# Transformer layer: GLU convolution, sliding-window attention, gated feed-forward and embedding gate

A Trainium2 kernel in raw Bass, and a series of changes to it. Each change is traced through the code, then its result is given.

The kernel runs one layer over 2048 tokens in four chunks of 512, each engine looping over them with its own instruction stream (the GPSIMD engine by pairs of weight blocks). The sync engine streams 122 weight blocks per chunk into two staging slots; the scalar engine rounds each block to `w_hi`, the GPSIMD engine forms the remainder `w_lo`, and the tensor engine adds three products per tile in the eight PSUM banks. The vector engine does most depthwise taps, rotary products, softmax scaling, norms and residuals, while the scalar engine does squares, exponentials, sigmoids and most copies out of PSUM. Counting semaphores order the engines: most thresholds are the chunk index times the increments per chunk, plus a position, plus a start offset where slots begin free. State that crosses chunks, such as `conv_halo` and the first columns of `k_dup`, stays in SBUF.

## The inputs

The reference program's inputs, by name, type and shape:

~~~text
x: float32 [1, 2048, 1024]
p: float32 [1, 1, 2048, 256]
positions: int32 [1, 2048]
g_pre_mix: float32 [1, 1024]
w_in: float32 [1, 1024, 3840]
conv_dw_w: float32 [1, 31, 512]
conv_dw_b: float32 [1, 512]
conv_ln_g: float32 [1, 512]
conv_ln_b: float32 [1, 512]
w_conv_out: float32 [1, 512, 1024]
attn_sinks: float32 [1, 8]
w_attn_out: float32 [1, 512, 1024]
w_out: float32 [1, 1024, 1024]
g_post_mix: float32 [1, 1024]
g_pre_ffn: float32 [1, 1024]
w_up: float32 [1, 1024, 5632]
ffn_dw_w: float32 [1, 3, 2816]
ffn_dw_b: float32 [1, 2816]
w_down: float32 [1, 2816, 1024]
g_post_ffn: float32 [1, 1024]
w_ple: float32 [1, 256, 1024]
w_ple_gate: float32 [1, 1024, 1024]
~~~

## The kernel

This version passes the check below. Parts that the changes do not touch are left out, as marked.

~~~python
from contextlib import ExitStack
import numpy as np
import concourse.bass as bass
from concourse import mybir
F32 = mybir.dt.float32
F32R = mybir.dt.float32r
I32 = mybir.dt.int32
ALU = mybir.AluOpType
ACT = mybir.ActivationFunctionType
AX = mybir.AxisListType
ds = bass.ds
P = 128
D = 1024
SEQ = 2048
T = 512
CHUNKS = SEQ // T
TT = T // P
KD_ = D // P
CONV = 512
NC = CONV // P
TAPS = 31
HALO = TAPS - 1
EARLY = 15
LATE = TAPS - EARLY
TAPS_A, TAPS_B = 6, 10
HEADS = 8
HD = 64
PAIRS = HEADS // 2
CH = 64
SUB = T // CH
FF = 2816
NF = FF // P
F1 = 16
F2 = NF - F1
PLE = 256
NP = PLE // P
EPS = 1e-6
SCALE = HD ** -0.5
SLOTS = 2
B_GLU = 0
B_QKV = B_GLU + 2 * NC
B_GA = B_QKV + PAIRS + 2
B_MRG = B_GA + KD_
B_WO = B_MRG + 2 * KD_
# ... lines 45 to 48 left out
B_WP = B_DN2 + F2 * KD_ // 8
B_PG = B_WP + NP * KD_ // 8
NB = B_PG + KD_
assert NB == 122 and all(b % 2 == 0 for b in (B_QKV, B_GA, B_MRG, B_WO, B_UP1, B_DN1, B_UP2, B_DN2, B_WP, B_PG, NB))
COLS = {}
def _col(name, n):
    COLS[name] = sum(w for _, w in COLS.values()), n
# ... lines 56 to 59 left out
NCOL = sum(w for _, w in COLS.values())
N_X, N_LN, N_POST, N_PRE, N_PF = range(5)
NORMS = 5
Q_LN, Q_POST, Q_PRE, Q_PF = 0, NC, NC + KD_, NC + 2 * KD_
NQ = NC + 3 * KD_
TWO_PI = 2 * np.pi
# ... lines 66 to 68 left out
MAGIC = 1.5 * 2 ** 23
PI_IN = 3.1415925
def build_kernel(nc, x, p, positions, weights, columns, identity, out):
    with ExitStack() as ctx:
        top = [(nc.sbuf_base + 63) // 64 * 64]
        def region(nbytes):
            at = top[0]
            top[0] += (nbytes + 63) // 64 * 64
            assert top[0] <= nc.sbuf_usable_end, top[0]
            return at
        def sb(name, shape, dt, at=None):
            n = 4 * int(np.prod(shape[1:]))
            return nc.alloc_sbuf_tensor_at(name, shape, dt, offset=region(n) if at is None else at)
        K = 1024
# ... lines 83 to 159 left out
        ps = ctx.enter_context(nc.psum_tensor("ps", [P, 8, T], F32))
        SMALL, BC = 6, 7
        XT_BANK = 2
        QK_BANK = 2, 3, 0, 1, 4
        V_BANK = 5
        GA_BANK = 2
        SC = 0
        PV = 6
        GB_BANK, CV_BANK, AT_BANK = (0, 2), (1, 3), (4, 5)
        WO_BANK = 0, 1, 2, 3, 4, 5, 0, 1
        DN1_BANK = 4
        DN2_BANK = 4, 5, 0, 1
        PLE_BANK = 2, 3, 4, 5, 0, 1, 2, 3
        PG_BANK = 4, 5, 0, 1, 2, 3, 4, 5
        OT_BANK = 6, 7, 0, 1
        def column(name, i=0):
            first, n = COLS[name]
            return col[:, ds(first + i, 1)] if not isinstance(i, int) else col[:, first + i:first + i + 1]
        def column_range(name):
            first, n = COLS[name]
            return col[:, first:first + n]
        def four(ap):
            return ap.rearrange("p (t n) -> p t n", t=TT)
        def sem(name):
            return ctx.enter_context(nc.semaphore(name))
# ... lines 185 to 216 left out
        SETUPS = 7
        block = ctx.enter_context(nc.Block())
        @block.sync
        def _(sp):
            sp.dma_start(col[:, :], columns).then_inc(const_loaded, 16)
            sp.dma_start(ident[:, :], identity).then_inc(const_loaded, 16)
            def load_x(token):
                sp.dma_start(x_rows[:, :, :], x[ds(token, T), :].rearrange("(t p) d -> p t d", p=P)).then_inc(x_loaded, 16)
                sp.dma_start(pos_i[:, :], positions[0:1, ds(token, T)].broadcast_to([P, T])).then_inc(pos_loaded, 16)
            load_x(0)
            with sp.Fori(0, CHUNKS) as c:
                def load_blocks(first, count):
                    with sp.Fori(0, count // 2) as i:
                        for par in range(2):
                            sp.wait_ge(w_lo_ready, c * NB + 2 * i + (first + par + 1))
                            sp.dma_start(w_stage[:, par].rearrange("p k n -> p (k n)"),
                                         weights[2 * i + (first + par)]).then_inc(w_loaded[par], 16)
                load_blocks(0, B_UP1)
                sp.wait_ge(c_lo, c * NC + NC)
                sp.dma_start(p_rows[:, :, :], p[ds(c * T, T), :].rearrange("(t p) d -> p t d", p=P)).then_inc(p_loaded, 16)
                load_blocks(B_UP1, NB - B_UP1)
                load_x(((c + 1) & (CHUNKS - 1)) * T)
        @block.gpsimd
        def _(pool):
            pool.sem_inc(w_lo_ready, SLOTS)
            with pool.Fori(0, CHUNKS * NB // 2) as i:
                for par in range(2):
                    pool.wait_ge(w_hi_ready, 2 * i + (par + 1))
                    nc.gpsimd.tensor_tensor(w_lo[:, par], w_stage[:, par], w_hi[:, par].bitcast(F32),
                                            ALU.subtract).then_inc(w_lo_ready, 1)
        @block.scalar
        def _(act):
# ... lines 249 to 256 left out
            act.wait_ge(setup, SETUPS)
            def x_square(c, t):
                if t == 0:
                    act.wait_ge(x_loaded, c * 16 + 16)
                copy(junk[:, :], x_rows[:, t], ACT.Square, accum_out=x_ss[:, t:t + 1]).then_inc(x_squared, 1)
                act.wait_ge(x_squared, c * TT + t + 1)
            def root(src, count):
                copy(n_root[:, :], src, ACT.Sqrt, bias=column("eps"), scale=1.0 / count).then_inc(root_ready, 1)
# ... lines 265 to 267 left out
            with act.Fori(0, CHUNKS) as c:
                def split(half, par):
                    act.wait_ge(block_done, c * NB + 2 * half + (par + 1))
                    act.wait_ge(w_loaded[par], (c * (NB // 2) + half + 1) * 16)
                    copy(w_hi[:, par], w_stage[:, par], ACT.Copy).then_inc(w_hi_ready, 1)
                def split_block(b):
                    split(b // 2, b % 2)
                def done(b):
                    act.wait_ge(block_done, c * NB + b + (1 + SLOTS))
                def square(q, src, slot):
                    act.wait_ge(ss_added, c * NQ + q + 1)
                    copy(sq[:, slot], src, ACT.Square).then_inc(sq_ready, 1)
# ... lines 280 to 285 left out
                def u_tiles(i):
                    for n in range(2):
                        act.wait_ge(ut_ready, c * KD_ + 2 * i + (n + 1))
                        copy(u_hi[:, 2 * i + n], u_tmp[:, n], ACT.Copy).then_inc(u_hi_ready, 1)
# ... lines 290 to 321 left out
                def attend_q(i):
                    for s in range(2):
                        now = ds(2 * CH * i + CH * s, CH)
                        copy(q_diag[0:CH, s, :, 0:CH], qT[0:CH, :, now], ACT.Copy)
                        copy(q_diag[CH:P, s, :, CH:P], qT[CH:P, :, now], ACT.Copy).then_inc(q_diag_ready, 1)
# ... lines 327 to 337 left out
                def attend_exp(i):
                    for s in range(2):
                        act.wait_ge(sm_ready, c * SUB + 2 * i + (s + 1))
                        for a in range(PAIRS):
                            copy(prob[:, s, a], ps[:, SC + s, P * a:P * a + P], ACT.Exp, bias=s_neg[:, s, a:a + 1],
                                 scale=SCALE, accum_out=s_den[:, s, a:a + 1])
                        copy(s_sinke[:, s], s_sink[:, s], ACT.Exp).then_inc(exp_done, 1)
# ... lines 345 to 372 left out
                def gate_b_tile(i, n):
                    act.wait_ge(merged, c * KD_ + 2 * i + (n + 1))
                    copy(gate_b[:, n], ps[:, GB_BANK[n]], ACT.Sigmoid).then_inc(gate_b_ready, 1)
                def centred_square(j):
                    act.wait_ge(ln_centred, c * NC + j + 1)
                    square(Q_LN + j, conv_acc[:, j], j % 2)
# ... lines 379 to 398 left out
                def merge_y(i):
                    for n in range(2):
                        act.wait_ge(yt_ready, c * KD_ + 2 * i + (n + 1))
                        copy(y_hi[:, 2 * i + n], y_tmp[:, n], ACT.Copy).then_inc(y_hi_ready, 1)
# ... lines 403 to 417 left out
                def out_projection(j):
                    done(B_WO + max(j, 3))
                    square(Q_POST + j, ps[:, WO_BANK[j]], j % 2)
                    copy(acc[:, j], ps[:, WO_BANK[j]], ACT.Copy).then_inc(y2_out, 1)
                for b in range(2, 6):
                    split_block(B_WO + b)
                act.wait_ge(merged, c * KD_ + (KD_ + 2))
                out_projection(0)
                out_projection(1)
# ... lines 427 to 438 left out
                def mid_tiles(i):
                    for n in range(2):
                        act.wait_ge(ss_added, c * NQ + Q_PRE + 2 * i + (n + 1))
                        act.wait_ge(h_mid, c * KD_ + 2 * i + (n + 1))
                        copy(y_hi[:, 2 * i + n], h[:, 2 * i + n], ACT.Identity, bias=0.0,
                             scale=column("g_pre_ffn", 2 * i + n)).then_inc(u2_hi, 1)
                        copy(sq[:, n], h[:, 2 * i + n], ACT.Square).then_inc(sq_ready, 1)
                with act.Fori(0, 2) as i:
# ... lines 447 to 457 left out
                def up(i, n, first_block, first_tile, splits=True):
# ... lines 459 to 462 left out
                    copy(g_conv[:, n], g_in[:, n, 0:T], ACT.Identity, bias=column("ffn_b", 2 * i + (first_tile + n)),
                         scale=column("ffn_w", 6 * i + 3 * (first_tile + n))).then_inc(tap0_ready, 1)
                    if splits:
                        split(first_block // 2 + 2 * i + (n + 1), 1)
# ... lines 467 to 499 left out
                for j in range(6):
                    if j == 0:
                        split(B_WP // 2 + 1, 0)
                    done(B_WP + j // 4)
                    copy(ple[:, j], ps[:, PLE_BANK[j]], ACT.Copy).then_inc(ple_out, 1)
                def h3_tiles(i):
                    for n in range(2):
                        act.wait_ge(h3_mid, c * KD_ + 2 * i + (n + 1))
                        copy(y_hi[:, 2 * i + n], h[:, 2 * i + n], ACT.Copy).then_inc(h3_hi, 1)
                split(B_PG // 2, 1)
                with act.Fori(0, 2) as i:
                    h3_tiles(i)
                split(B_PG // 2 + 1, 0)
                h3_tiles(2)
                split(B_PG // 2 + 1, 1)
                h3_tiles(3)
                for j in range(6, KD_):
                    copy(ple[:, j], ps[:, PLE_BANK[j]], ACT.Copy).then_inc(ple_out, 1)
                def ple_gate(j):
                    done(B_PG + max(j, 3))
                    act.wait_ge(out_ready, c * KD_ + j + 1)
                    copy(ple_sg[:, j % 2], ps[:, PG_BANK[j]], ACT.Sigmoid).then_inc(ple_sig, 1)
                def out_rows(f):
                    act.wait_ge(ot_done, c * KD_ + f + 1)
                    copy(ple[:, f], ps[:, OT_BANK[f % 4]], ACT.Copy).then_inc(os_out, 1)
                    act.wait_ge(os_out, c * KD_ + f + 5)
                    act.dma_start(out[ds(c * T, T), P * f:P * f + P].rearrange("(t p) d -> p t d", p=P),
                                  four(ple[:, f])).then_inc(out_stored, 16)
# ... lines 528 to 533 left out
                ple_gate(3)
                split(B_PG // 2 + 3, 1)
                ple_gate(4)
                out_rows(0)
                ple_gate(5)
                out_rows(1)
                ple_gate(6)
                out_rows(2)
                out_rows(3)
                ple_gate(7)
                for t in range(TT):
                    x_square(c + 1, t)
                    out_rows(4 + t)
                root(x_ss[:, :], D)
            act.wait_ge(out_stored, (CHUNKS + 1) * 16 * KD_)
        @block.tensor
        def _(pe):
            pe.sem_inc(block_done, SLOTS)
            pe.wait_ge(const_loaded, 32)
            pe.wait_ge(setup, SETUPS)
            with pe.Fori(0, CHUNKS) as c:
                def ready(b):
                    pe.wait_ge(w_lo_ready, c * NB + b + (1 + SLOTS))
                def product(bank, par, kk, hi, lo, start, stop):
                    nc.tensor.matmul(bank, w_hi[:, par, kk], hi, start=start, stop=False)
                    nc.tensor.matmul(bank, w_hi[:, par, kk], lo, start=False, stop=False)
                    return nc.tensor.matmul(bank, w_lo[:, par, kk], hi, start=False, stop=stop)
                def full_block(b, par, bank, hi, lo, between=None):
                    ready(b)
                    for k in range(8):
                        if k == 4 and between is not None:
                            between()
                        last = product(ps[:, bank], par, k, hi[:, k], lo[:, k], k == 0, k == 7)
                    last.then_inc(block_done, 1)
                def four_by_tile(b, banks, hi, lo, hi_there, lo_there):
                    for k in range(8):
                        if k % 2 == 0:
                            ready(b + k // 2)
                        pe.wait_ge(hi_there, c * KD_ + (k + 1))
                        par, first = k // 2 % 2, k % 2 * 4
                        for o in range(4):
                            nc.tensor.matmul(ps[:, banks[o]], w_hi[:, par, first + o], hi[:, k], start=(k == 0), stop=False)
                            nc.tensor.matmul(ps[:, banks[o]], w_lo[:, par, first + o], hi[:, k], start=False, stop=False)
                        pe.wait_ge(lo_there, c * KD_ + (k + 1))
                        for o in range(4):
                            last = nc.tensor.matmul(ps[:, banks[o]], w_hi[:, par, first + o], lo[:, k], start=False,
                                                    stop=(k == 7))
                        if k % 2 == 1:
                            last.then_inc(block_done, 1)
                def token_sums(n, q_end):
                    pe.wait_ge(ss_added, c * NQ + (q_end + 2))
                    for t in range(TT):
                        last = nc.tensor.matmul(ps[:, SMALL, t:t + 1], ssum[:, P * t:P * t + P], ones[:, 0:1],
                                                start=True, stop=True)
                    last.then_inc(ssum_done, 1)
                def spread(n):
                    pe.wait_ge(diag_ready, c * NORMS + (n + 1))
                    nc.tensor.matmul(ps[:, BC], ones[:, :], diag[:, :, :].rearrange("p t n -> p (t n)"),
                                     start=True, stop=True).then_inc(bc_ready, 1)
                pe.wait_ge(x_loaded, c * 16 + 16)
                pe.wait_ge(ple_sig, c * KD_ + 2)
                for f in range(KD_):
                    if f >= 4:
                        pe.wait_ge(h_loaded, c * KD_ + f - 3)
                    for t in range(TT):
                        last = nc.tensor.transpose(ps[:, XT_BANK + f % 4, P * t:P * t + P], x_rows[:, t, P * f:P * f + P], ident[:, :])
                    last.then_inc(xt_done, 1)
                pe.wait_ge(os_out, c * KD_ + 4)
                spread(N_X)
                pe.wait_ge(h_loaded, c * KD_ + KD_)
                four_by_tile(B_GLU, (0, 1, 2, 3), u_hi, u_lo, u_hi_ready, u_ready)
                for b in range(4, 8):
                    full_block(B_GLU + b, b % 2, b, u_hi, u_lo)
                for j in range(PAIRS + 1):
                    glu_tile = QK_BANK[j] // 2
                    pe.wait_ge(glu_done, c * NC + (glu_tile + 3))
                    full_block(B_QKV + j, j % 2, QK_BANK[j], u_hi, u_lo)
                ready(B_QKV + PAIRS + 1)
# ... lines 612 to 619 left out
                def scores(i):
                    for s in range(2):
                        pe.wait_ge(q_diag_ready, c * SUB + 2 * i + (s + 1))
                        for a in range(PAIRS):
                            lhs = q_diag[:, s, a]
# ... lines 625 to 634 left out
                def attend(i, more):
# ... lines 636 to 641 left out
                    for s in range(2):
                        pe.wait_ge(pn_ready, c * SUB + 2 * i + (s + 1))
                        pe.wait_ge(ao_lo, c * SUB + 2 * i + (s + 1))
                        for a in range(PAIRS):
                            last = nc.tensor.transpose(ps[:, PV + s, P * a:P * a + P], prob[:, s, a], ident[:, :])
# ... lines 647 to 649 left out
                    for s in range(2):
                        pe.wait_ge(pt_ready, c * SUB + 2 * i + (s + 1))
                        pe.wait_ge(v_cur_ready, c * SUB + 2 * i + (s + 1))
                        for a in range(PAIRS):
                            last = nc.tensor.matmul(ps[:, PV + s, P * a:P * a + P],
# ... lines 655 to 661 left out
                def attention_outs(i, b, par):
                    ready(b)
                    for n in range(2):
                        pe.wait_ge(merged, c * KD_ + 2 * i + (n + 1))
                        for k in range(NC):
                            last = product(ps[:, AT_BANK[n]], par, NC * n + k, ca_hi[:, NC + k], ca_lo[:, NC + k],
                                           k == 0, k == NC - 1)
                    last.then_inc(block_done, 1)
                def conv_outs(i, b, par):
                    ready(b)
                    pe.wait_ge(merged, c * KD_ + 2 * i + 2)
                    for k in range(NC):
                        pe.wait_ge(c_lo, c * NC + (k + 1))
                        for n in range(2):
                            last = product(ps[:, CV_BANK[n]], par, 2 * k + n, ca_hi[:, k], ca_lo[:, k], k == 0, k == NC - 1)
                    last.then_inc(block_done, 1)
                def conv_mean():
                    pe.wait_ge(ao_lo, c * SUB + (SUB + 2))
                    pe.wait_ge(ln_summed, c * (NC - 1) + NC - 1)
                    nc.tensor.matmul(ps[:, BC], ones[:, :], ssum[:, :], start=True, stop=True).then_inc(mean_ready, 1)
# ... lines 682 to 685 left out
                token_sums(N_LN, Q_LN + NC)
                pe.wait_ge(gate_b_ready, c * KD_ + 1)
                full_block(B_MRG + 3, 1, GB_BANK[0], u_hi, u_lo, between=lambda: spread(N_LN))
                conv_outs(0, B_MRG + 4, 0)
                pe.wait_ge(gate_b_ready, c * KD_ + 2)
                full_block(B_MRG + 5, 1, GB_BANK[1], u_hi, u_lo)
                attention_outs(1, B_MRG + 6, 0)
                conv_outs(1, B_MRG + 7, 1)
                with pe.Fori(2, KD_ // 2) as i:
                    for n in range(2):
                        pe.wait_ge(gate_b_ready, c * KD_ + 2 * i + (n - 1))
                        full_block(B_MRG + 4 * i + n, n, GB_BANK[n], u_hi, u_lo)
                    attention_outs(i, B_MRG + 4 * i + 2, 0)
                    conv_outs(i, B_MRG + 4 * i + 3, 1)
                pe.wait_ge(merged, c * KD_ + (KD_ + 0))
                pe.wait_ge(part_a_ready, c * KD_ + KD_)
                four_by_tile(B_WO, WO_BANK[0:4], y_hi, y_lo, y_hi_ready, y_lo_ready)
                pe.wait_ge(merged, c * KD_ + (KD_ + 2))
                for j in range(4, KD_):
                    if j >= 6:
                        pe.wait_ge(y2_out, c * KD_ + (j - 6 + 1 + 4))
                    full_block(B_WO + j, j % 2, WO_BANK[j], y_hi, y_lo)
                token_sums(N_POST, Q_POST + KD_)
                spread(N_POST)
                pe.wait_ge(y2_out, c * KD_ + (KD_ + 4))
                four_by_tile(B_UP1, (0, 1, 2, 3), y_hi, y_lo, u2_hi, u2_lo)
                token_sums(N_PRE, Q_PRE + KD_)
                full_block(B_UP1 + 4, 0, 4, y_hi, y_lo, between=lambda: spread(N_PRE))
                full_block(B_UP1 + 5, 1, 5, y_hi, y_lo)
                def up_pair(i, n, first_block, first_tile):
                    pe.wait_ge(val_read, c * NF + 2 * i + (first_tile + n + 1))
                    for half in range(2):
                        full_block(first_block + 4 * i + 2 * n + half, half, 2 * n + half, y_hi, y_lo)
# ... lines 719 to 800 left out
        def _(dve):
            V = nc.vector
# ... lines 803 to 807 left out
            V.memset(v_even[:, :, :], 0.0).then_inc(setup, 1)
            V.memset(conv_halo[:, :, :], 0.0).then_inc(setup, 1)
            V.memset(ffn_halo[:, :, :], 0.0).then_inc(setup, 1)
            V.memset(s_den[:, :, :], 0.0).then_inc(setup, 1)
            dve.wait_ge(const_loaded, 32)
            dve.wait_ge(setup, SETUPS)
            def norm(c, n, src, count):
                at = (c * NORMS + n) * 6
                dve.wait_ge(root_ready, c * NORMS + (n + 1))
                V.tensor_scalar(n_var[:, :], src, 1.0 / count, EPS, ALU.mult, ALU.add).then_inc(norm_step, 1)
                V.reciprocal(n_r[:, :], n_root[:, :]).then_inc(norm_step, 1)
                dve.wait_ge(norm_step, at + 2)
                V.tensor_tensor(n_t[:, :], n_r[:, :], n_r[:, :], ALU.mult).then_inc(norm_step, 1)
                dve.wait_ge(norm_step, at + 3)
                V.tensor_tensor(n_t[:, :], n_t[:, :], n_var[:, :], ALU.mult).then_inc(norm_step, 1)
                dve.wait_ge(norm_step, at + 4)
                V.tensor_scalar(n_t[:, :], n_t[:, :], -0.5, 1.5, ALU.mult, ALU.add).then_inc(norm_step, 1)
                dve.wait_ge(norm_step, at + 5)
                V.tensor_tensor(n_r[:, :], n_r[:, :], n_t[:, :], ALU.mult).then_inc(norm_step, 1)
                dve.wait_ge(norm_step, at + 6)
                V.tensor_tensor(diag[:, :, :], ident[:, :].unsqueeze(1).broadcast_to([P, TT, P]),
                                n_r[:, :].unsqueeze(2).broadcast_to([P, TT, P]), ALU.mult).then_inc(diag_ready, 1)
            def angles(c):
                dve.wait_ge(pos_loaded, c * 16 + 16)
                step = [0]
                def trig_link(ins):
                    step[0] += 1
                    ins.then_inc(trig_step, 1)
                    dve.wait_ge(trig_step, c * 14 + step[0])
                trig_link(V.tensor_copy(angle[:, :], pos_i[:, :]))
                trig_link(V.tensor_scalar(angle[:, :], angle[:, :], column("inv_freq"), None, ALU.mult))
                for s in range(2):
                    r = trig[:, s]
                    trig_link(V.tensor_scalar(turns[:, :], angle[:, :], float(1 / TWO_PI), 0.25 * s, ALU.mult, ALU.add))
                    trig_link(V.tensor_scalar(turns[:, :], turns[:, :], MAGIC, -MAGIC, ALU.add, ALU.add))
                    trig_link(V.scalar_tensor_tensor(r, turns[:, :], -C1, angle[:, :], ALU.mult, ALU.add))
                    trig_link(V.scalar_tensor_tensor(r, turns[:, :], -C2, r, ALU.mult, ALU.add))
                    trig_link(V.scalar_tensor_tensor(r, turns[:, :], -C3, r, ALU.mult, ALU.add))
                    trig_link(V.tensor_scalar(r, r, s * np.pi / 2, PI_IN, ALU.add, ALU.min))
                    V.tensor_scalar(r, r, -PI_IN, None, ALU.max).then_inc(trig_ready, 1)
                assert step[0] == 14
            angles(0)
            norm(0, N_X, x_ss[:, :], D)
            with dve.Fori(0, CHUNKS) as c:
                def done(b):
                    dve.wait_ge(block_done, c * NB + b + (1 + SLOTS))
                def zero_sum(which):
                    V.memset(ssum[:, :], 0.0).then_inc(ss_zeroed, 1)
                def add_square(q, slot, which):
                    dve.wait_ge(ss_zeroed, c * 4 + (which + 1))
                    dve.wait_ge(sq_ready, c * NQ + q + 1)
                    dve.wait_ge(ss_added, c * NQ + q + 2)
                    V.tensor_tensor(ssum[:, :], ssum[:, :], sq[:, slot], ALU.add).then_inc(ss_added, 1)
                dve.wait_ge(bc_ready, c * NORMS + N_X + 1)
                for j in range(KD_ + 1):
                    if j < KD_:
                        dve.wait_ge(h_loaded, c * KD_ + j + 1)
                        if j >= 2:
                            dve.wait_ge(u_ready, c * KD_ + j - 1)
                        V.scalar_tensor_tensor(u_tmp[:, j % 2], h[:, j], column("g_pre_mix", j), ps[:, BC],
                                               ALU.mult, ALU.mult).then_inc(ut_ready, 1)
                    if j >= 1:
                        dve.wait_ge(u_hi_ready, c * KD_ + j)
                        V.tensor_tensor(u_lo[:, j - 1], u_tmp[:, (j - 1) % 2], u_hi[:, j - 1].bitcast(F32),
                                        ALU.subtract).then_inc(u_ready, 1)
                def tap(j, t, count):
                    src = conv_in[:, ds(j, 1), t:t + T].rearrange("p o t -> p (o t)")
                    dst = conv_acc[:, ds(j, 1)].rearrange("p o t -> p (o t)")
                    if t == 0:
                        V.tensor_scalar(dst, src, column("conv_w", j * TAPS), column("conv_b", j),
                                        ALU.mult, ALU.add).then_inc(conv_tap, 1)
                    else:
                        dve.wait_ge(conv_tap, c * (NC * TAPS) + count)
                        V.scalar_tensor_tensor(dst, src, column("conv_w", j * TAPS + t), dst, ALU.mult,
                                               ALU.add).then_inc(conv_tap, 1)
                dve.wait_ge(glu_sig, c * NC + 1)
                V.tensor_copy(conv_in[:, :, 0:HALO], conv_halo[:, :, :]).then_inc(halo_in, 1)
                with dve.Fori(0, NC // 2) as i:
                    dve.wait_ge(halo_in, c + 1)
                    for n in range(2):
                        dve.wait_ge(glu_sig, c * NC + 2 * i + (n + 1))
                        V.tensor_tensor(conv_in[:, 2 * i + n, HALO:], ps[:, 4 * i + 2 * n], glu_sg[:, n], ALU.mult).then_inc(glu_done, 1)
                        dve.wait_ge(glu_done, c * NC + 2 * i + (n + 3))
                        for t in range(EARLY):
                            tap(2 * i + n, t, (2 * i + n) * EARLY + t)
                    dve.wait_ge(conv_tap, c * (NC * TAPS) + (2 * i + 2) * EARLY)
                dve.wait_ge(trig_done, c * 2 + 2)
                V.tensor_copy(k_dup[:, :, 0:CH], k_dup[:, :, T:T + CH]).then_inc(k_halo, 1)
                dve.wait_ge(k_halo, c + 1)
                for j in range(PAIRS + 1):
                    if j == PAIRS:
                        V.memset(q_diag[:, :, :, :], 0.0).then_inc(q_zeroed, 1)
                    at = (c * (PAIRS + 1) + j) * 2
                    done(B_QKV + j)
                    dve.wait_ge(rope_swapped, c * (PAIRS + 1) + j + 1)
                    V.tensor_tensor(rope_a[:, j % 2], ps[:, QK_BANK[j]], cos_t[:, :], ALU.mult).then_inc(rope_step, 1)
                    V.tensor_tensor(rope_b[:, j % 2], rope_b[:, j % 2], sin_t[:, :], ALU.mult).then_inc(rope_step, 1)
                    dve.wait_ge(rope_step, at + 2)
                    if j < PAIRS:
                        V.tensor_tensor(qT[:, j], rope_a[:, j % 2], rope_b[:, j % 2], ALU.add).then_inc(rope_done, 1)
                    else:
                        for g in range(2):
                            for to in range(2):
                                last = V.tensor_tensor(k_dup[CH * to:CH * to + CH, g, CH:], rope_a[CH * g:CH * g + CH, j % 2],
                                                       rope_b[CH * g:CH * g + CH, j % 2], ALU.add)
                        last.then_inc(rope_done, 1)
                    dve.wait_ge(rope_done, c * (PAIRS + 1) + j + 1)
                def score_maxima(i):
                    step = [0]
                    def link(ins):
                        step[0] += 1
                        ins.then_inc(sm_step, 1)
                        dve.wait_ge(sm_step, c * (SUB // 2 * 5) + i * 5 + step[0])
                    for s in range(2):
                        scores = four(ps[:, SC + s])
                        dve.wait_ge(qk_done, c * SUB + 2 * i + (s + 1))
                        if s == 0:
                            link(V.tensor_tensor(scores[:, :, CH:], scores[:, :, CH:],
                                                 prev_bias[:, :].unsqueeze(1).broadcast_to([P, PAIRS, CH]), ALU.add))
                            V.memset(prev_bias[:, :], 0.0)
                        link(V.tensor_reduce(s_max[:, s], scores, AX.X, ALU.max))
                        link(V.scalar_tensor_tensor(s_m[:, s], s_max[:, s], SCALE, column_range("sinks"), ALU.mult, ALU.max))
                        V.tensor_tensor(s_sink[:, s], column_range("sinks"), s_m[:, s], ALU.subtract)
                        V.tensor_scalar(s_neg[:, s], s_m[:, s], -1.0, None, ALU.mult).then_inc(sm_ready, 1)
                def attend(i, more):
                    step = [0]
                    def link(ins):
                        step[0] += 1
                        ins.then_inc(pn_step, 1)
                        dve.wait_ge(pn_step, c * (SUB // 2 * 4) + i * 4 + step[0])
                    def taps(first, end):
                        for t in range(first, end):
                            tap(i, EARLY + t, NC * EARLY + i * LATE + t)
                    for s in range(2):
                        dve.wait_ge(exp_done, c * SUB + 2 * i + (s + 1))
                        link(V.tensor_tensor(s_den[:, s], s_den[:, s], s_sinke[:, s], ALU.add))
                        link(V.reciprocal(s_rec[:, s], s_den[:, s]))
                        V.tensor_tensor(prob[:, s], prob[:, s], s_rec[:, s].unsqueeze(2).broadcast_to([P, PAIRS, P]),
                                        ALU.mult).then_inc(pn_ready, 1)
                    V.tensor_copy(conv_halo[:, ds(i, 1)], conv_in[:, ds(i, 1), T:])
                    taps(0, TAPS_A if more else LATE)
                    if more:
                        score_maxima(i + 1)
                        taps(TAPS_A, TAPS_B)
                    for s in range(2):
                        dve.wait_ge(ao_hi, c * SUB + 2 * i + (s + 1))
                        now = ds(2 * CH * i + CH * s, CH)
                        ao = four(ps[:, PV + s])
                        V.tensor_tensor(ca_lo[0:CH, NC:, now], ao[0:CH, :, 0:CH], ca_hi[0:CH, NC:, now].bitcast(F32), ALU.subtract)
                        V.tensor_tensor(ca_lo[CH:P, NC:, now], ao[CH:P, :, CH:P], ca_hi[CH:P, NC:, now].bitcast(F32),
                                        ALU.subtract).then_inc(ao_lo, 1)
                    if more:
                        taps(TAPS_B, LATE)
                        dve.wait_ge(conv_tap, c * (NC * TAPS) + NC * EARLY + i * LATE + LATE)
                score_maxima(0)
                with dve.Fori(0, SUB // 2 - 1) as i:
                    attend(i, True)
                attend(SUB // 2 - 1, False)
                dve.wait_ge(conv_tap, c * (NC * TAPS) + NC * TAPS)
                for j in range(1, NC):
                    V.tensor_tensor(ssum[:, :], conv_acc[:, 0] if j == 1 else ssum[:, :], conv_acc[:, j], ALU.add).then_inc(ln_summed, 1)
                    dve.wait_ge(ln_summed, c * (NC - 1) + j)
                dve.wait_ge(mean_ready, c + 1)
# ... lines 971 to 986 left out
                with dve.Fori(0, KD_ // 2) as i:
                    done(B_MRG + 4)
                    done(B_MRG + 4 * i + 3)
                    for n in range(2):
                        item = c * KD_ + 2 * i + (n + 1)
                        V.tensor_tensor(part_a[:, n], ps[:, CV_BANK[n]], gate_a[:, 2 * i + n], ALU.mult).then_inc(part_a_ready, 1)
                        dve.wait_ge(gate_b_ready, item)
                        V.tensor_tensor(part_b[:, n], ps[:, AT_BANK[n]], gate_b[:, n], ALU.mult).then_inc(merged, 1)
                        dve.wait_ge(part_a_ready, item)
                        dve.wait_ge(merged, item + 2)
                        V.tensor_tensor(y_tmp[:, n], part_a[:, n], part_b[:, n], ALU.add).then_inc(yt_ready, 1)
                        dve.wait_ge(y_hi_ready, item)
# ... lines 999 to 1008 left out
                dve.wait_ge(bc_ready, c * NORMS + N_POST + 1)
                def normed(j, gain, step):
                    V.scalar_tensor_tensor(h_tmp[:, j % 2], acc[:, j], column(gain, j), ps[:, BC],
                                           ALU.mult, ALU.mult).then_inc(step, 1)
                def residual(j, step, there):
                    dve.wait_ge(step, c * KD_ + j + 1)
                    V.tensor_tensor(h[:, j], h[:, j], h_tmp[:, j % 2], ALU.add).then_inc(there, 1)
                normed(0, "g_post_mix", mid_step)
                for j in range(KD_ + 2):
                    if j + 1 < KD_:
                        if j >= 1:
                            dve.wait_ge(h_mid, c * KD_ + j)
                        normed(j + 1, "g_post_mix", mid_step)
                    if j < KD_:
                        residual(j, mid_step, h_mid)
                    if 1 <= j <= KD_:
                        dve.wait_ge(u2_hi, c * KD_ + j)
                        V.scalar_tensor_tensor(y_lo[:, j - 1], h[:, j - 1], column("g_pre_ffn", j - 1),
                                               y_hi[:, j - 1].bitcast(F32), ALU.mult, ALU.subtract).then_inc(u2_lo, 1)
                    if j >= 2:
                        add_square(Q_PRE + j - 2, j % 2, 2)
                norm(c, N_PRE, ps[:, SMALL, 0:TT], D)
                def up(i, first_block, first_tile, banks=(0, 2)):
# ... lines 1032 to 1034 left out
                    for n in range(2):
# ... lines 1036 to 1039 left out
                        def value():
                            done(first_block + (3 if together else 4 * i + 2 * n + 1))
                            V.tensor_tensor(f_val[:, n], ps[:, banks[n] + 1], r_ffn[:, :], ALU.mult).then_inc(val_read, 1)
# ... lines 1043 to 1045 left out
                        dve.wait_ge(ffn_step, at + 2)
                        V.tensor_scalar(halo, g_in[:, n, T:], 1.0, None, ALU.mult).then_inc(g_in_ready, 1)
                        if together:
                            value()
# ... lines 1050 to 1076 left out
                    done(B_DN2 + (F2 * (j + 1) - 1) // 8)
                    V.tensor_tensor(acc[:, j], acc[:, j], ps[:, DN2_BANK[j % 4]], ALU.add).then_inc(d2_acc, 1)
                    if j >= 1:
                        add_square(Q_PF + j - 1, (j - 1) % 2, 3)
                add_square(Q_PF + KD_ - 1, (KD_ - 1) % 2, 3)
                norm(c, N_PF, ps[:, SMALL, 0:TT], D)
                dve.wait_ge(bc_ready, c * NORMS + N_PF + 1)
                normed(0, "g_post_ffn", h3_step)
                for j in range(KD_ + 1):
                    if j + 1 < KD_:
                        if j >= 1:
                            dve.wait_ge(h3_mid, c * KD_ + j)
                        normed(j + 1, "g_post_ffn", h3_step)
                    if j < KD_:
                        residual(j, h3_step, h3_mid)
                    if j >= 1:
                        dve.wait_ge(h3_hi, c * KD_ + j)
                        V.tensor_tensor(y_lo[:, j - 1], h[:, j - 1], y_hi[:, j - 1].bitcast(F32),
                                        ALU.subtract).then_inc(h3_lo, 1)
                with dve.Fori(0, KD_ // 2) as i:
                    dve.wait_ge(ple_out, c * KD_ + KD_)
                    for n in range(2):
                        item = c * KD_ + 2 * i + (n + 1)
                        dve.wait_ge(ple_sig, item + 2)
                        V.tensor_tensor(ple_t[:, n], ple[:, 2 * i + n], ple_sg[:, n], ALU.mult).then_inc(ple_mul, 1)
                        dve.wait_ge(ple_mul, item)
                        V.tensor_tensor(h[:, 2 * i + n], h[:, 2 * i + n], ple_t[:, n], ALU.add).then_inc(out_ready, 1)
                    dve.wait_ge(out_ready, c * KD_ + 2 * i + 4)
                angles(c + 1)
                norm(c + 1, N_X, x_ss[:, :], D)
def _tiles(w, rows, cols):
    return [w[r * P:(r + 1) * P, n * P:(n + 1) * P] for r, n in zip(rows, cols)]
def weight_stream(w_in, w_conv_out, w_attn_out, w_out, w_up, w_down, w_ple, w_ple_gate):
    tiles = []
    def column_of(w, n, rows=None):
        tiles.extend(_tiles(w, rows or range(w.shape[0] // P), [n] * (len(rows) if rows else w.shape[0] // P)))
    def four_by_tile(w, columns):
        for k in range(8):
            for n in columns:
                tiles.extend(_tiles(w, [k], [n]))
    def pairs(w, js, second):
        for j in js:
            column_of(w, j)
            column_of(w, second + j)
    four_by_tile(w_in, (0, NC, 1, NC + 1))
    pairs(w_in, range(2, NC), NC)
    first = 2 * NC
    for j in range(PAIRS + 2):
        column_of(w_in, first + j)
    first += PAIRS + 2
    for j in range(KD_):
        column_of(w_in, first + j)
    for j in range(0, KD_, 2):
        column_of(w_in, first + KD_ + j)
        column_of(w_in, first + KD_ + j + 1)
        column_of(w_attn_out, j)
        column_of(w_attn_out, j + 1)
        for k in range(NC):
            tiles.extend(_tiles(w_conv_out, [k, k], [j, j + 1]))
    first = 8 * (B_MRG + 3)
    conv_outs, gate_b = tiles[first:first + 8], tiles[first + 8:first + 16]
    tiles[first:first + 16] = gate_b + conv_outs
    four_by_tile(w_out, range(4))
    for j in range(4, KD_):
        column_of(w_out, j)
    four_by_tile(w_up, (0, NF, 1, NF + 1))
    pairs(w_up, range(2, F1), NF)
    for j in range(KD_):
        column_of(w_down, j, list(range(F1)))
    pairs(w_up, range(F1, NF), NF)
    for j in range(KD_):
        column_of(w_down, j, list(range(F1, NF)))
    for j in range(KD_):
        column_of(w_ple, j)
    four_by_tile(w_ple_gate, range(4))
    for j in range(4, KD_):
        column_of(w_ple_gate, j)
    stream = np.stack(tiles).reshape(NB, 8, P, P)
    return np.ascontiguousarray(stream.transpose(0, 2, 1, 3)).reshape(NB, P, 8 * P)
def column_array(g_pre_mix, conv_dw_w, conv_dw_b, conv_ln_g, conv_ln_b, g_post_mix, g_pre_ffn, ffn_dw_w, ffn_dw_b,
                 g_post_ffn, attn_sinks):
    def cols(v):
        return v.reshape(-1, P).T
    def taps(w):
        return w.T.reshape(-1, P, w.shape[0]).transpose(1, 0, 2).reshape(P, -1)
# ... lines 1162 to 1164 left out
    parts = {
# ... lines 1166 to 1169 left out
        "inv_freq": np.tile(inv_freq, P // half)[:, None], "sin_sign": sign[:, None],
# ... lines 1171 to 1173 left out
def kernel(x, p, positions, g_pre_mix, w_in, conv_dw_w, conv_dw_b, conv_ln_g, conv_ln_b, w_conv_out, attn_sinks,
# ... lines 1175 to 1190 left out
    args = {k: nc.dram_tensor(f"in_{k}", a.shape, mybir.dt.from_np(a.dtype), kind="ExternalInput").ap()
            for k, a in arrays.items()}
    out = nc.dram_tensor("out_h", (SEQ, D), F32, kind="ExternalOutput").ap()
# ... lines 1194 to 1197 left out
~~~

## The check

Each version is built for the chip and then run in the instruction-level simulator with its race detector on. The run must end, and the outputs must be finite and agree with the reference within bounds. A version can fail by a data race (a PSUM bank conflict among them), a semaphore race, a deadlock, NaN or inf, wrong values, a read of memory that it has not written, or a refusal by the build. The simulator fills memory that was never written with NaN and refuses most reads of bytes that still belong to an earlier tile.

## Change 1, to the kernel above

~~~diff
--- before.py
+++ after.py
@@ -870,31 +870,37 @@
                         dve.wait_ge(u_hi_ready, c * KD_ + j)
                         V.tensor_tensor(u_lo[:, j - 1], u_tmp[:, (j - 1) % 2], u_hi[:, j - 1].bitcast(F32),
                                         ALU.subtract).then_inc(u_ready, 1)
-                def tap(j, t, count):
-                    src = conv_in[:, ds(j, 1), t:t + T].rearrange("p o t -> p (o t)")
-                    dst = conv_acc[:, ds(j, 1)].rearrange("p o t -> p (o t)")
-                    if t == 0:
+                def tap(j, t, count, beside):
+                    src = conv_in[:, j, ds(t, T)]
+                    dst = conv_acc[:, j]
+                    if isinstance(t, int) and t == 0:
                         V.tensor_scalar(dst, src, column("conv_w", j * TAPS), column("conv_b", j),
                                         ALU.mult, ALU.add).then_inc(conv_tap, 1)
                     else:
-                        dve.wait_ge(conv_tap, c * (NC * TAPS) + count)
-                        V.scalar_tensor_tensor(dst, src, column("conv_w", j * TAPS + t), dst, ALU.mult,
+                        dve.wait_ge(conv_tap, c * (NC * TAPS) + (count - beside + 1))
+                        V.scalar_tensor_tensor(dst, src, column("conv_w", t + j * TAPS), dst, ALU.mult,
                                                ALU.add).then_inc(conv_tap, 1)
+                def early_taps(pair, first, end):
+                    for t in range(first, end):
+                        for n in range(2):
+                            tap(2 * pair + n, t, 2 * (pair * EARLY + t) + n, 2)
+                def glu(pair):
+                    for j in (2 * pair, 2 * pair + 1):
+                        dve.wait_ge(glu_sig, c * NC + j + 1)
+                        V.tensor_tensor(conv_in[:, j, HALO:], ps[:, 2 * j], glu_sg[:, j % 2], ALU.mult).then_inc(glu_done, 1)
+                    dve.wait_ge(glu_done, c * NC + 2 * pair + 4)
                 dve.wait_ge(glu_sig, c * NC + 1)
                 V.tensor_copy(conv_in[:, :, 0:HALO], conv_halo[:, :, :]).then_inc(halo_in, 1)
-                with dve.Fori(0, NC // 2) as i:
-                    dve.wait_ge(halo_in, c + 1)
-                    for n in range(2):
-                        dve.wait_ge(glu_sig, c * NC + 2 * i + (n + 1))
-                        V.tensor_tensor(conv_in[:, 2 * i + n, HALO:], ps[:, 4 * i + 2 * n], glu_sg[:, n], ALU.mult).then_inc(glu_done, 1)
-                        dve.wait_ge(glu_done, c * NC + 2 * i + (n + 3))
-                        for t in range(EARLY):
-                            tap(2 * i + n, t, (2 * i + n) * EARLY + t)
-                    dve.wait_ge(conv_tap, c * (NC * TAPS) + (2 * i + 2) * EARLY)
+                dve.wait_ge(halo_in, c + 1)
+                glu(0)
+                early_taps(0, 0, EARLY)
+                glu(1)
+                V.tensor_copy(conv_halo[:, :, :], conv_in[:, :, T:])
                 dve.wait_ge(trig_done, c * 2 + 2)
                 V.tensor_copy(k_dup[:, :, 0:CH], k_dup[:, :, T:T + CH]).then_inc(k_halo, 1)
                 dve.wait_ge(k_halo, c + 1)
                 for j in range(PAIRS + 1):
+                    early_taps(1, min(EARLY, 4 * j), min(EARLY, 4 * j + 4))
                     if j == PAIRS:
                         V.memset(q_diag[:, :, :, :], 0.0).then_inc(q_zeroed, 1)
                     at = (c * (PAIRS + 1) + j) * 2
@@ -936,15 +942,14 @@
                         ins.then_inc(pn_step, 1)
                         dve.wait_ge(pn_step, c * (SUB // 2 * 4) + i * 4 + step[0])
                     def taps(first, end):
-                        for t in range(first, end):
-                            tap(i, EARLY + t, NC * EARLY + i * LATE + t)
+                        for n in range(first, end):
+                            tap(n % NC, i * (LATE // NC) + (EARLY + n // NC), i * LATE + (NC * EARLY + n), NC)
                     for s in range(2):
                         dve.wait_ge(exp_done, c * SUB + 2 * i + (s + 1))
                         link(V.tensor_tensor(s_den[:, s], s_den[:, s], s_sinke[:, s], ALU.add))
                         link(V.reciprocal(s_rec[:, s], s_den[:, s]))
                         V.tensor_tensor(prob[:, s], prob[:, s], s_rec[:, s].unsqueeze(2).broadcast_to([P, PAIRS, P]),
                                         ALU.mult).then_inc(pn_ready, 1)
-                    V.tensor_copy(conv_halo[:, ds(i, 1)], conv_in[:, ds(i, 1), T:])
                     taps(0, TAPS_A if more else LATE)
                     if more:
                         score_maxima(i + 1)
@@ -1015,9 +1020,12 @@
                     V.tensor_tensor(h[:, j], h[:, j], h_tmp[:, j % 2], ALU.add).then_inc(there, 1)
                 normed(0, "g_post_mix", mid_step)
                 for j in range(KD_ + 2):
+                    if j == 0:
+                        residual(0, mid_step, h_mid)
+                        normed(1, "g_post_mix", mid_step)
+                        continue
                     if j + 1 < KD_:
-                        if j >= 1:
-                            dve.wait_ge(h_mid, c * KD_ + j)
+                        dve.wait_ge(h_mid, c * KD_ + j)
                         normed(j + 1, "g_post_mix", mid_step)
                     if j < KD_:
                         residual(j, mid_step, h_mid)
~~~

The change interleaves the depthwise-convolution taps across tiles, copies `conv_halo` once after `glu(1)` instead of per tile in `attend`, and issues `residual(0)` ahead of the second `normed`. Two things are to be checked: whether each `conv_tap` wait covers the previous tap on the same `conv_acc` tile, and whether the `conv_halo` copy takes finished `conv_in` columns that the next chunk then reads.

Each round of `early_taps` issues one tap on each of two tiles, so the previous tap on a tile lies two back. Pair 0 has counts 0 to 29 and pair 1 has 30 to 59, the rope loop taking 4, 4, 4, 3 and 0 rounds. `count` equals the taps already issued, so `count - 2 + 1` is the value set by the tap two back. Late taps rotate over four tiles from count 60 with `beside` 4. The first on tile 2 waits for 59, set by its early tap at count 58; tile 3 waits for 60. Four calls of 16 reach 124, which is `NC * TAPS`.

`glu(1)` returns after all four multiplies, since `2 * pair + 4` includes the start offset of two. The copy then takes finished columns 512 to 541. The old halo was read before `halo_in` reached c + 1. The waited `k_halo` copy stands behind the halo copy, and the Trainium skill's page "PSUM — Partial Sum Buffer" calls the VectorE queue strict FIFO, so `conv_halo` is complete before the next chunk. `residual(0)` and `normed(1)` use different `h_tmp` slots, so swapping them is safe.

Verdict: it passes the check.

Result: the version passed the check.

## Change 2, to the kernel above

~~~diff
--- before.py
+++ after.py
@@ -913,15 +913,16 @@
                         last.then_inc(rope_done, 1)
                     dve.wait_ge(rope_done, c * (PAIRS + 1) + j + 1)
                 def score_maxima(i):
-                    step = [0]
+                    first = isinstance(i, int)
+                    step = [0 if first else 1]
                     def link(ins):
                         step[0] += 1
                         ins.then_inc(sm_step, 1)
-                        dve.wait_ge(sm_step, c * (SUB // 2 * 5) + i * 5 + step[0])
+                        dve.wait_ge(sm_step, c * (SUB // 2 * 4 + 1) + i * 4 + step[0])
                     for s in range(2):
                         scores = four(ps[:, SC + s])
                         dve.wait_ge(qk_done, c * SUB + 2 * i + (s + 1))
-                        if s == 0:
+                        if s == 0 and first:
                             link(V.tensor_tensor(scores[:, :, CH:], scores[:, :, CH:],
                                                  prev_bias[:, :].unsqueeze(1).broadcast_to([P, PAIRS, CH]), ALU.add))
                             V.memset(prev_bias[:, :], 0.0)
~~~

The change adds `prev_bias` to the scores only in the `score_maxima(0)` call and renumbers the `sm_step` thresholds to match. Two things are to be checked: whether every `sm_step` wait equals the number of links issued by then, across calls and chunks, and whether `prev_bias` is zero at every later call, so that leaving out the addition keeps the scores the same.

`score_maxima(0)` receives a Python int, so `step` starts at 0 and it issues five links: one addition, two reductions and two `scalar_tensor_tensor`. The other calls pass `i + 1` with `i` the variable of `dve.Fori(0, SUB // 2 - 1)`, three trips. There `step` starts at 1 and four links follow, so the first waits for `c * 17 + 4 + 2` when i + 1 is 1. Five links came before it and it is the sixth. The last link of call 3 waits for 12 + 5 = 17, and 5 + 3 * 4 = 17 is `SUB // 2 * 4 + 1`. The next chunk starts at that base, so every threshold equals the links issued.

The addition's link is waited on before `V.memset(prev_bias[:, :], 0.0)`, so the bias is read before it is cleared. The memset runs in chunk 0's first call. From then on `prev_bias` is zero, and each dropped addition added 0.0. The reduction now follows `dve.wait_ge(qk_done, c * SUB + 2 * i + (s + 1))` directly, which orders it behind the score matmuls.

Verdict: it passes the check.

Result: the version passed the check.

## Change 3, on top of change 1

~~~diff
--- before.py
+++ after.py
@@ -166,7 +166,7 @@
         SC = 0
         PV = 6
         GB_BANK, CV_BANK, AT_BANK = (0, 2), (1, 3), (4, 5)
-        WO_BANK = 0, 1, 2, 3, 4, 5, 0, 1
+        WO_BANK = 0, 2, 6, 7, 1, 3, 4, 5
         DN1_BANK = 4
         DN2_BANK = 4, 5, 0, 1
         PLE_BANK = 2, 3, 4, 5, 0, 1, 2, 3
@@ -506,9 +506,9 @@
                     for n in range(2):
                         act.wait_ge(h3_mid, c * KD_ + 2 * i + (n + 1))
                         copy(y_hi[:, 2 * i + n], h[:, 2 * i + n], ACT.Copy).then_inc(h3_hi, 1)
+                h3_tiles(0)
                 split(B_PG // 2, 1)
-                with act.Fori(0, 2) as i:
-                    h3_tiles(i)
+                h3_tiles(1)
                 split(B_PG // 2 + 1, 0)
                 h3_tiles(2)
                 split(B_PG // 2 + 1, 1)
@@ -540,11 +540,16 @@
                 ple_gate(6)
                 out_rows(2)
                 out_rows(3)
+                x_square(c + 1, 0)
+                x_square(c + 1, 1)
                 ple_gate(7)
-                for t in range(TT):
-                    x_square(c + 1, t)
-                    out_rows(4 + t)
+                out_rows(4)
+                out_rows(5)
+                x_square(c + 1, 2)
+                x_square(c + 1, 3)
                 root(x_ss[:, :], D)
+                out_rows(6)
+                out_rows(7)
             act.wait_ge(out_stored, (CHUNKS + 1) * 16 * KD_)
         @block.tensor
         def _(pe):
@@ -697,14 +702,12 @@
                         full_block(B_MRG + 4 * i + n, n, GB_BANK[n], u_hi, u_lo)
                     attention_outs(i, B_MRG + 4 * i + 2, 0)
                     conv_outs(i, B_MRG + 4 * i + 3, 1)
-                pe.wait_ge(merged, c * KD_ + (KD_ + 0))
-                pe.wait_ge(part_a_ready, c * KD_ + KD_)
+                pe.wait_ge(gate_b_ready, c * KD_ + KD_)
                 four_by_tile(B_WO, WO_BANK[0:4], y_hi, y_lo, y_hi_ready, y_lo_ready)
                 pe.wait_ge(merged, c * KD_ + (KD_ + 2))
                 for j in range(4, KD_):
-                    if j >= 6:
-                        pe.wait_ge(y2_out, c * KD_ + (j - 6 + 1 + 4))
                     full_block(B_WO + j, j % 2, WO_BANK[j], y_hi, y_lo)
+                pe.wait_ge(y2_out, c * KD_ + (4 + 4))
                 token_sums(N_POST, Q_POST + KD_)
                 spread(N_POST)
                 pe.wait_ge(y2_out, c * KD_ + (KD_ + 4))
@@ -846,7 +849,6 @@
                     trig_link(V.tensor_scalar(r, r, s * np.pi / 2, PI_IN, ALU.add, ALU.min))
                     V.tensor_scalar(r, r, -PI_IN, None, ALU.max).then_inc(trig_ready, 1)
                 assert step[0] == 14
-            angles(0)
             norm(0, N_X, x_ss[:, :], D)
             with dve.Fori(0, CHUNKS) as c:
                 def done(b):
@@ -870,6 +872,7 @@
                         dve.wait_ge(u_hi_ready, c * KD_ + j)
                         V.tensor_tensor(u_lo[:, j - 1], u_tmp[:, (j - 1) % 2], u_hi[:, j - 1].bitcast(F32),
                                         ALU.subtract).then_inc(u_ready, 1)
+                angles(c)
                 def tap(j, t, count, beside):
                     src = conv_in[:, j, ds(t, T)]
                     dst = conv_acc[:, j]
@@ -900,7 +903,7 @@
                 V.tensor_copy(k_dup[:, :, 0:CH], k_dup[:, :, T:T + CH]).then_inc(k_halo, 1)
                 dve.wait_ge(k_halo, c + 1)
                 for j in range(PAIRS + 1):
-                    early_taps(1, min(EARLY, 4 * j), min(EARLY, 4 * j + 4))
+                    early_taps(1, EARLY * j // (PAIRS + 1), EARLY * (j + 1) // (PAIRS + 1))
                     if j == PAIRS:
                         V.memset(q_diag[:, :, :, :], 0.0).then_inc(q_zeroed, 1)
                     at = (c * (PAIRS + 1) + j) * 2
@@ -1091,9 +1094,12 @@
                 dve.wait_ge(bc_ready, c * NORMS + N_PF + 1)
                 normed(0, "g_post_ffn", h3_step)
                 for j in range(KD_ + 1):
+                    if j == 0:
+                        residual(0, h3_step, h3_mid)
+                        normed(1, "g_post_ffn", h3_step)
+                        continue
                     if j + 1 < KD_:
-                        if j >= 1:
-                            dve.wait_ge(h3_mid, c * KD_ + j)
+                        dve.wait_ge(h3_mid, c * KD_ + j)
                         normed(j + 1, "g_post_ffn", h3_step)
                     if j < KD_:
                         residual(j, h3_step, h3_mid)
@@ -1110,7 +1116,6 @@
                         dve.wait_ge(ple_mul, item)
                         V.tensor_tensor(h[:, 2 * i + n], h[:, 2 * i + n], ple_t[:, n], ALU.add).then_inc(out_ready, 1)
                     dve.wait_ge(out_ready, c * KD_ + 2 * i + 4)
-                angles(c + 1)
                 norm(c + 1, N_X, x_ss[:, :], D)
 def _tiles(w, rows, cols):
     return [w[r * P:(r + 1) * P, n * P:(n + 1) * P] for r, n in zip(rows, cols)]
~~~

The change reassigns `WO_BANK`, alters `tensor` waits around the output projection, reorders `scalar` and `vector` steps, respaces early taps, and computes `angles(c)` once inside each chunk. Two things are to be checked: whether every `pos_i` load, the last included, is waited on before the kernel ends, and whether banks 6 and 7 are free whenever the projection, `token_sums` and `spread` write them.

`load_x(0)` runs once before the `sync` loop, and `load_x(((c + 1) & (CHUNKS - 1)) * T)` closes each of four trips. `pos_i` is therefore loaded five times and `pos_loaded` goes up to 5 * 16 = 80. The wait on it is `dve.wait_ge(pos_loaded, c * 16 + 16)` in `angles`. In the version it starts from, `angles` is called with 0 and then with c + 1 up to 4, so its last wait asks for 80. Here `angles(c)` runs with c from 0 to 3, and its last wait asks for 64.

The fifth load's increment is thus left without a wait, and the program can end with it outstanding. That load rereads the first chunk's positions and feeds no output, so the values are unharmed; the rule broken is that a DMA's increment be ordered before the end.

For the banks, `WO_BANK[2]` and `WO_BANK[3]` are 6 and 7. `pe.wait_ge(y2_out, c * KD_ + (4 + 4))`, with its offset of four, covers the first four copies before `token_sums` and `spread` write there.

Verdict: it fails with a semaphore race.

Result: the version failed with a semaphore race.

~~~text
SemaphoreRace: The program ends on core 0 but no engine of the core is ordered after these semaphore increments. Wait for each on core 0 before the program ends (a plain Pool drain also waits for Pool's own DMAs):
  semaphore $102 pos_loaded: SP (I-223) (incremented it to 80)
~~~

## Change 4, to the kernel above

~~~diff
--- before.py
+++ after.py
@@ -702,9 +702,8 @@
                 four_by_tile(B_WO, WO_BANK[0:4], y_hi, y_lo, y_hi_ready, y_lo_ready)
                 pe.wait_ge(merged, c * KD_ + (KD_ + 2))
                 for j in range(4, KD_):
-                    if j >= 6:
-                        pe.wait_ge(y2_out, c * KD_ + (j - 6 + 1 + 4))
                     full_block(B_WO + j, j % 2, WO_BANK[j], y_hi, y_lo)
+                pe.wait_ge(y2_out, c * KD_ + (4 + 4))
                 token_sums(N_POST, Q_POST + KD_)
                 spread(N_POST)
                 pe.wait_ge(y2_out, c * KD_ + (KD_ + 4))
@@ -847,7 +846,6 @@
                     V.tensor_scalar(r, r, -PI_IN, None, ALU.max).then_inc(trig_ready, 1)
                 assert step[0] == 14
             angles(0)
-            norm(0, N_X, x_ss[:, :], D)
             with dve.Fori(0, CHUNKS) as c:
                 def done(b):
                     dve.wait_ge(block_done, c * NB + b + (1 + SLOTS))
@@ -858,6 +856,13 @@
                     dve.wait_ge(sq_ready, c * NQ + q + 1)
                     dve.wait_ge(ss_added, c * NQ + q + 2)
                     V.tensor_tensor(ssum[:, :], ssum[:, :], sq[:, slot], ALU.add).then_inc(ss_added, 1)
+                def load_h(first, end):
+                    for j in range(first, end):
+                        dve.wait_ge(xt_done, c * KD_ + j + 1)
+                        V.tensor_scalar(h[:, j], ps[:, XT_BANK + j % 4], 1.0, None, ALU.mult).then_inc(h_loaded, 1)
+                load_h(0, 4)
+                norm(c, N_X, x_ss[:, :], D)
+                load_h(4, KD_)
                 dve.wait_ge(bc_ready, c * NORMS + N_X + 1)
                 for j in range(KD_ + 1):
                     if j < KD_:
~~~

The change replaces the `y2_out` waits inside the output projection with one after it, adds `load_h` on the vector engine, and moves the first `norm` into the chunk loop. Two things are to be checked: whether `norm` for `N_X` runs once per chunk, matching the `norm_step` and `diag_ready` thresholds, and whether each `h` tile is written, and `h_loaded` incremented, exactly once per chunk.

`norm(c, N_X, x_ss[:, :], D)` now stands inside the loop, while `norm(c + 1, N_X, x_ss[:, :], D)` still closes each trip. Chunk 0 ends with the norm for chunk 1, and chunk 1 issues it again. `norm_step` then runs six increments ahead of `at`, and `diag_ready` one ahead. That fault needs a second trip; the next one is met in the first.

The kernel before this diff already meets `pe.wait_ge(h_loaded, c * KD_ + KD_)` with eight increments a chunk, and the diff deletes none. `load_h` adds eight more, so 16 increments face thresholds that count 8. In chunk 0, the transposes of f = 0 fill bank 2 and raise `xt_done` to 1, which releases `load_h` to read bank 2 for j = 0. Those of f = 4 also go to bank `XT_BANK + f % 4` = 2 and need only `h_loaded` at 1, which the existing load of tile 0 supplies. Nothing orders the vector read before them. The Trainium skill's page "PSUM — Partial Sum Buffer" states that two engines on one bank and quadrant collide without arbitration.

Verdict: it fails with a data race.

Result: the version failed with a data race.

~~~text
PsumBankConflict: PSUM bank conflict (core 0): DVE READ(ps) and the earlier PE WRITE(ps) both use PSUM bank 2, partitions 0-31, and nothing orders them: the earlier instruction is PE instruction #20 and engine DVE is only synchronized with PE instructions through #4. Two engines may not access one 2048-byte PSUM bank within the same 32-partition quadrant at the same time, reads included and whether or not their bytes overlap (here partitions 0-127 on PE and 0-127 on DVE): the bank is one single-ported RAM per partition and the hardware does not arbitrate. On trn2 the NEFF runs to completion and NRT reports TRAINIUM_NC_ERROR_TYPE_PSUM_COLLISION (NRT_EXEC_COMPLETED_WITH_ERR, code 1004), a colliding read can return corrupted data and a colliding Activation or DVE write is mostly dropped; measured for every pairing of a PE write, an Activation read or write and a DVE read or write in one block, clean across quadrants and across banks. Order the two with a semaphore wait, or put them on different banks. (neuron-cc's scheduler fences such pairs, in a pass concourse does not run; Tile serializes the accesses to each PSUM bank.)
[cut]
~~~

## Change 5, on top of change 1

~~~diff
--- before.py
+++ after.py
@@ -166,7 +166,7 @@
         SC = 0
         PV = 6
         GB_BANK, CV_BANK, AT_BANK = (0, 2), (1, 3), (4, 5)
-        WO_BANK = 0, 1, 2, 3, 4, 5, 0, 1
+        WO_BANK = 0, 2, 6, 7, 1, 3, 4, 5
         DN1_BANK = 4
         DN2_BANK = 4, 5, 0, 1
         PLE_BANK = 2, 3, 4, 5, 0, 1, 2, 3
@@ -506,9 +506,9 @@
                     for n in range(2):
                         act.wait_ge(h3_mid, c * KD_ + 2 * i + (n + 1))
                         copy(y_hi[:, 2 * i + n], h[:, 2 * i + n], ACT.Copy).then_inc(h3_hi, 1)
+                h3_tiles(0)
                 split(B_PG // 2, 1)
-                with act.Fori(0, 2) as i:
-                    h3_tiles(i)
+                h3_tiles(1)
                 split(B_PG // 2 + 1, 0)
                 h3_tiles(2)
                 split(B_PG // 2 + 1, 1)
@@ -540,11 +540,16 @@
                 ple_gate(6)
                 out_rows(2)
                 out_rows(3)
+                x_square(c + 1, 0)
+                x_square(c + 1, 1)
                 ple_gate(7)
-                for t in range(TT):
-                    x_square(c + 1, t)
-                    out_rows(4 + t)
+                out_rows(4)
+                out_rows(5)
+                x_square(c + 1, 2)
+                x_square(c + 1, 3)
                 root(x_ss[:, :], D)
+                out_rows(6)
+                out_rows(7)
             act.wait_ge(out_stored, (CHUNKS + 1) * 16 * KD_)
         @block.tensor
         def _(pe):
@@ -697,8 +702,7 @@
                         full_block(B_MRG + 4 * i + n, n, GB_BANK[n], u_hi, u_lo)
                     attention_outs(i, B_MRG + 4 * i + 2, 0)
                     conv_outs(i, B_MRG + 4 * i + 3, 1)
-                pe.wait_ge(merged, c * KD_ + (KD_ + 0))
-                pe.wait_ge(part_a_ready, c * KD_ + KD_)
+                pe.wait_ge(gate_b_ready, c * KD_ + KD_)
                 four_by_tile(B_WO, WO_BANK[0:4], y_hi, y_lo, y_hi_ready, y_lo_ready)
                 pe.wait_ge(merged, c * KD_ + (KD_ + 2))
                 for j in range(4, KD_):
@@ -870,6 +874,7 @@
                         dve.wait_ge(u_hi_ready, c * KD_ + j)
                         V.tensor_tensor(u_lo[:, j - 1], u_tmp[:, (j - 1) % 2], u_hi[:, j - 1].bitcast(F32),
                                         ALU.subtract).then_inc(u_ready, 1)
+                angles(c)
                 def tap(j, t, count, beside):
                     src = conv_in[:, j, ds(t, T)]
                     dst = conv_acc[:, j]
@@ -900,7 +905,7 @@
                 V.tensor_copy(k_dup[:, :, 0:CH], k_dup[:, :, T:T + CH]).then_inc(k_halo, 1)
                 dve.wait_ge(k_halo, c + 1)
                 for j in range(PAIRS + 1):
-                    early_taps(1, min(EARLY, 4 * j), min(EARLY, 4 * j + 4))
+                    early_taps(1, EARLY * j // (PAIRS + 1), EARLY * (j + 1) // (PAIRS + 1))
                     if j == PAIRS:
                         V.memset(q_diag[:, :, :, :], 0.0).then_inc(q_zeroed, 1)
                     at = (c * (PAIRS + 1) + j) * 2
@@ -1091,9 +1096,12 @@
                 dve.wait_ge(bc_ready, c * NORMS + N_PF + 1)
                 normed(0, "g_post_ffn", h3_step)
                 for j in range(KD_ + 1):
+                    if j == 0:
+                        residual(0, h3_step, h3_mid)
+                        normed(1, "g_post_ffn", h3_step)
+                        continue
                     if j + 1 < KD_:
-                        if j >= 1:
-                            dve.wait_ge(h3_mid, c * KD_ + j)
+                        dve.wait_ge(h3_mid, c * KD_ + j)
                         normed(j + 1, "g_post_ffn", h3_step)
                     if j < KD_:
                         residual(j, h3_step, h3_mid)
@@ -1110,8 +1118,8 @@
                         dve.wait_ge(ple_mul, item)
                         V.tensor_tensor(h[:, 2 * i + n], h[:, 2 * i + n], ple_t[:, n], ALU.add).then_inc(out_ready, 1)
                     dve.wait_ge(out_ready, c * KD_ + 2 * i + 4)
-                angles(c + 1)
                 norm(c + 1, N_X, x_ss[:, :], D)
+            dve.wait_ge(pos_loaded, (CHUNKS + 1) * 16)
 def _tiles(w, rows, cols):
     return [w[r * P:(r + 1) * P, n * P:(n + 1) * P] for r, n in zip(rows, cols)]
 def weight_stream(w_in, w_conv_out, w_attn_out, w_out, w_up, w_down, w_ple, w_ple_gate):
~~~

The change reassigns `WO_BANK`, waits on `gate_b_ready` before the output projection, reorders `scalar` and `vector` steps, respaces early taps, and places `angles(c)` inside the chunk loop with a final `pos_loaded` wait. Two things are to be checked: whether `angles` runs once per chunk, matching the `trig_step` and `trig_ready` thresholds, and whether banks 6 and 7 are read out before `token_sums` and `spread` overwrite them.

One run of `angles` makes 14 `trig_link` steps, two before the loop over `s` and six for each `s`, and raises `trig_ready` twice. Its waits ask for `c * 14 + step[0]`. `angles(0)` still runs before the chunk loop, and `angles(c)` now runs inside, so c = 0 is served twice and the calls are 0, 0, 1, 2, 3.

After the first run `trig_step` is 14. In chunk 0 the second run issues `V.tensor_copy(angle[:, :], pos_i[:, :])` and waits for 1, which is already met. The following `V.tensor_scalar` by `column("inv_freq")` reads `angle` with no completed wait on that copy. The Trainium skill's page "VectorE: DVE Perf Modes" states that a read directly behind a write on this engine can see stale data without a semaphore, so the hazard is real on the chip.

The projection comes later in the chunk. Banks 6 and 7 hold j = 2 and 3, which `out_projection` squares and then copies. `token_sums` waits on `ss_added` for all eight squares, and the square for j = 7 is queued behind those copies on the strict FIFO scalar queue.

Verdict: it fails with a data race.

Result: the version failed with a data race.

~~~text
RaceCondition: Single-core race (core 0)
READ(angle_79) without proper synchronization with prior op WRITE(angle_79) which is DVE instruction #47, but this READ is only synchronized with DVE instructions through #44.
Prior Instruction I-4758 : DVE TensorCopy wait:S[pos_loaded]>=R[DVE_tmp_4755] out=[dt.float32@angle_79_set:[[512, 128], [1, 512]]] in=[dt.int32@pos_i_78_set:[[512, 128], [1, 512]]]  update:S[trig_step]++1
[cut]
~~~
